# A change to a kernel

A Trainium2 kernel in raw Bass. Each change is traced through the code before it is run; then its result is given, and at the end why.

## The inputs

From the reference program:

~~~python
D_MODEL = 1024
BATCH = 1
SEQ = 1024
DEPTH = 2
DEC_BATCH = 8
DEC_SEQ = 16
PAST_LEN = 256
CHUNK = 64
HGRN_BLOCK = 16
N_AB = (DEPTH + 1) // 2
N_C = DEPTH // 2
H_A = 8
HD_A = 64
W_A = H_A * HD_A
LORA_W = 64
LORA_A = 64
LORA_G = 128
A_COLS = 3 * W_A + LORA_W + LORA_A + LORA_G
A_SPLITS = (W_A, 2 * W_A, 3 * W_A, 3 * W_A + LORA_W, 3 * W_A + LORA_W + LORA_A)
LNX_EPS = 64e-5
H_B = 16
HD_B = 64
W_B = H_B * HD_B
G_B = 2
N_B = 128
CONV_W = 4
XBC = W_B + 2 * G_B * N_B
B_COLS = W_B + XBC + H_B
IN_AB = A_COLS + B_COLS
MIX_AB = W_A + W_B
H_C = 8
DK_C = 128
DV_C = 128
W_C = H_C * DK_C
IN_C = 4 * W_C
D_FF = -(-8 * D_MODEL // (3 * 256)) * 256
kernel_name = 'rwkv7_mamba2_hgrn2_streaming_encoder_step'
~~~

The reference program's inputs, by name, type and shape:

~~~text
x_prompt: float32 [1, 1024, 1024]
x_sample: float32 [8, 16, 1024]
state_rwkv: float32 [8, 1, 8, 64, 64]
state_rwkv_shift: float32 [8, 1, 1792]
state_ssm: float32 [8, 1, 16, 64, 128]
state_conv: float32 [8, 1, 3, 1536]
state_hgrn: float32 [8, 1, 8, 128, 128]
c_prompt: float32 [1, 1024]
c_sample: float32 [8, 1024]
norm_mix_w: float32 [2, 1024]
norm_ffn_w: float32 [2, 1024]
norm_out_w: float32 [1024]
ada_w: float32 [2, 1024, 6144]
ada_b: float32 [2, 6144]
w_in_ab: float32 [1, 1024, 4368]
w_out_ab: float32 [1, 1536, 1024]
mu_a: float32 [1, 1792]
w0: float32 [1, 512]
w2: float32 [1, 64, 512]
a0: float32 [1, 512]
a2: float32 [1, 64, 512]
g2: float32 [1, 128, 512]
k_k: float32 [1, 512]
k_a: float32 [1, 512]
r_k: float32 [1, 8, 64]
lnx_w: float32 [1, 512]
lnx_b: float32 [1, 512]
conv_w: float32 [1, 4, 1536]
conv_b: float32 [1, 1536]
dt_bias: float32 [1, 16]
a_log: float32 [1, 16]
d_skip: float32 [1, 16]
norm_b_w: float32 [1, 1024]
w_in_c: float32 [1, 1024, 4096]
w_out_c: float32 [1, 1024, 1024]
lb_param: float32 [1, 1024]
norm_c_w: float32 [1, 1024]
w_gate: float32 [2, 1024, 2816]
w_up: float32 [2, 1024, 2816]
w_down: float32 [2, 2816, 1024]
~~~

## The kernel

This version passes the check below. Parts that the changes do not touch are left out, as marked.

~~~python
import math
from contextlib import ExitStack, contextmanager
import concourse.bass as bass
from concourse import mybir
F32 = mybir.dt.float32
F32R = mybir.dt.float32r
ACT = mybir.ActivationFunctionType
ALU = mybir.AluOpType
ds = bass.ds
P = 128
D = 1024
KD = D // P
TP = 1024
NS, LS = 8, 16
T = TP + NS * LS
SHIFTS = 10
NT = T // P
# ... lines 18 to 38 left out
IN_AB = 4368
NAB = IN_AB // P
IN_C = 4096
NC_ = IN_C // P
HALO = 3
# ... lines 44 to 57 left out
class Phase:
# ... lines 59 to 70 left out
    def sems(self, names):
        new = [self.nc.alloc_semaphore(f"{self.name}_{n}") for n in names.split()]
        self.own_sems += new
        return new
    def block(self):
        return self.ctx.enter_context(self.nc.Block())
def prologue(nc, g, A):
    KS = 2
    PER = KD // KS
    with Phase(nc, "pro") as ph:
# ... lines 81 to 94 left out
        (step, params_in, cond_in, states_in, silu_done, cond_T, params_T, conv_T, first_out, x_T, x_out,
         pm_zero, k_done, rows_out, turned, mod_done, summed, squared) = ph.sems(
            "step params_in cond_in states_in silu_done cond_T params_T conv_T first_out x_T x_out "
            "pm_zero k_done rows_out turned mod_done halves_summed squared")
        x_in = ph.sems(" ".join(f"x_in{t}" for t in range(NT)))
        w_in = ph.sems(" ".join(f"w_in{n}" for n in range(PER)))
# ... lines 101 to 115 left out
        def _(act):
# ... lines 117 to 123 left out
            nc.scalar.activation(sc_rows[:, :], c_rows[:, :], ACT.Silu).then_inc(silu_done, 1)
# ... lines 125 to 145 left out
        def _(pool):
            n = [0]
            def then(ins):
                ins.then_inc(step, 1)
                n[0] += 1
                pool.wait_ge(step, n[0])
# ... lines 152 to 159 left out
            then(nc.gpsimd.memset(g.blockmask[:, :], 1.0))
            keep(g.blockmask[:, :], 0, 1, [[-BLK, NB]])
            keep(g.blockmask[:, :], BLK - 1, -1, [[BLK, NB]])
# ... lines 163 to 203 left out
        def _(pe):
# ... lines 205 to 219 left out
            pe.wait_ge(silu_done, 1)
# ... lines 221 to 265 left out
    at = quad * 16
# ... lines 267 to 271 left out
    at = ROW_A["norm_ffn_w" if which else "norm_mix_w"] + layer * KD
    nc.vector.scalar_tensor_tensor(g.scale[:, layer, which, :, :], g.modcol(layer, 3 * which + 1), 1.0,
                                   bc(g.colA[:, at:at + KD], 2, SEQS), ALU.add, ALU.mult)
class Later:
    RING = 2
    def __init__(self, nc, g, ph, zeroed, turned, rows, slots, first, room):
        self.nc, self.g, self.acc, self.acc_turned, self.rows = nc, g, zeroed, turned, rows
        self.w = room.rearrange("p (r n) -> p r n", r=self.RING)
        self.step_in = ph.sems(" ".join(f"ada_in{i}" for i in range(self.RING)))
        self.pm_zero, self.step_done, self.rows_out, self.turned, self.mod_done = ph.sems(
# ... lines 282 to 337 left out
class Ring:
    def __init__(self, nc, g, ph, kt):
# ... lines 340 to 344 left out
        names = ph.sems("raw_in0 raw_in1 hi_half0 hi_half1 split0 split1 mult0 mult1 used0 used1 held half_split0 half_split1")
        self.raw_in, self.hi_half, self.split, self.mult, self.used = (names[i:i + 2] for i in range(0, 10, 2))
        self.held, self.half_split = names[10], names[11:]
    def load(self, sp, s, u, kt, src, at, cols=P):
        if is_zero(s) and u == 0:
            return
        at = reg(sp, at)
# ... lines 352 to 365 left out
    def split_step(self, pool, s, u, kt, cols=P, by_half=False, others=False):
# ... lines 367 to 372 left out
        pool.sem_inc(self.held, 1)
        if not is_zero(s):
            pool.wait_ge(self.mult[u], s)
            pool.sem_inc(self.held, 1)
# ... lines 377 to 391 left out
    def multiply(self, pe, s, u, kt, xH, xL, before=None, rows=P, wide=False, by_half=False, ks=None, passed=None):
# ... lines 393 to 407 left out
    def products(self, u, kt, ks, chunks, xH, xL, before=None, rows=P, wide=False, passed=None):
# ... lines 409 to 449 left out
def project_gates(nc, g, weights):
# ... lines 451 to 461 left out
    with Phase(nc, "in_c") as ph:
# ... lines 463 to 470 left out
        (parked, biased, act_done0, act_done1, weighted, abs_done, log_exp, log_ln, key_arg, keys_done, log_done,
         stored0, stored1, keys_stored, log_stored, sums_done) = ph.sems(
# ... lines 473 to 483 left out
        def _(sp):
# ... lines 485 to 489 left out
            def to_pT(row, ap, signal):
                sp.dma_start(g.pT[row * P:(row + 1) * P, HALO:HALO + T], ap).then_inc(signal, 16)
# ... lines 492 to 508 left out
            for j in range(n_pairs):
# ... lines 510 to 515 left out
                if j == half + HC + 1:
# ... lines 517 to 519 left out
                    sp.dma_start(g.late_first[:, :, :],
                                 g.pT[3 * HC * P:5 * HC * P, HALO:HALO + P].rearrange("(j p) c -> p j c", p=P)
# ... lines 522 to 526 left out
        def _(pool):
            n = [0]
            def then(ins):
                ins.then_inc(sums_done, 1)
                n[0] += 1
                pool.wait_ge(sums_done, n[0])
# ... lines 533 to 554 left out
            def set_row_half():
                pairs = g.blockmask[:, :].rearrange("p (i e) -> p i e", e=2)
                then(nc.gpsimd.tensor_tensor(g.row_half[:, :], pairs[:, 0, :], pairs[:, 1, :], ALU.add))
                then(nc.gpsimd.tensor_tensor(g.row_half[:, :], g.row_half[:, :], pairs[:, 2, :], ALU.add))
                then(nc.gpsimd.tensor_tensor(g.row_half[:, :], g.row_half[:, :], pairs[:, 3, :], ALU.add))
# ... lines 560 to 572 left out
            for j in range(1, n_pairs):
                m.pool_group(pool, j, lambda: sums_of_pair(j))
# ... lines 575 to 580 left out
        def _(act):
# ... lines 582 to 606 left out
            for j in range(1, n_pairs):
# ... lines 608 to 610 left out
                if kind(i, 0) == FORGET:
                    if i == half:
                        nc.scalar.preload_act_table_set("natural_log_exp_and_others")
# ... lines 614 to 676 left out
class GatedAdd:
    def __init__(self, nc, g, ph, ring, gate, sq):
        self.nc, self.g, self.ring, self.gate, self.sq = nc, g, ring, gate, sq
        self.tmp = ph.sb("tmp", [P, 2, NS * LS])
        self.added, self.sq_done, self.sum_done = ph.sems("added sq_done sum_done")
# ... lines 682 to 685 left out
        two = 2 * CH
# ... lines 687 to 709 left out
def mixer_out(nc, g, weights, parts, gate, name, following, states_out, x_in, room=None):
    parked = g.hidden
    kt = max(parts)
    with Phase(nc, name) as ph:
# ... lines 714 to 717 left out
        hi_done, lo_done, passed = ph.sems("hi_done lo_done passed")
# ... lines 719 to 802 left out
class Mixed:
    def __init__(self, nc, g, ph, layer, which, groups, out1, out2, room, room2, tail=True, rstd=None, ms=None):
# ... lines 805 to 809 left out
        self.S = ph.sb("S", [P, 2, HALF, P])
# ... lines 811 to 819 left out
        (self.raw1_in, self.raw2_in, self.b_hi, self.t_hi, self.h_hi, self.b_lo, self.t_lo, self.h_lo, self.diff_half,
         self.diff_set, self.ms_step, self.samples_ready, self.sq_done, self.sums_mm, self.ln_done, self.rstd_done) = ph.sems(
            "raw1_in raw2_in b_hi t_hi h_hi b_lo t_lo h_lo diff_half "
            "diff_set ms_step samples_ready sq_done sums_mm ln_done rstd_done")
        self.a11_hi, self.a12_hi, self.s1_hi, self.s2_hi, self.s4_hi, self.a22_hi, self.s3_hi, self.a21_hi = ph.sems(
            "a11_hi a12_hi s1_hi s2_hi s4_hi a22_hi s3_hi a21_hi")
        self.a11_lo, self.a12_lo, self.s1_lo, self.s2_lo, self.s4_lo, self.a22_lo, self.s3_lo, self.a21_lo = ph.sems(
            "a11_lo a12_lo s1_lo s2_lo s4_lo a22_lo s3_lo a21_lo")
        self.s1_set, self.s2_set, self.s4_set, self.s3_set = ph.sems("s1_set s2_set s4_set s3_set")
        (self.p1_mm, self.p2_mm, self.p5_mm, self.p6_mm, self.p3_mm, self.p7_mm, self.p4_mm, self.far1a_mm, self.far1_mm,
         self.far2b_mm, self.far2_mm) = ph.sems("p1_mm p2_mm p5_mm p6_mm p3_mm p7_mm p4_mm far1a_mm far1_mm far2b_mm far2_mm")
        (self.p1_copied, self.u2_copied, self.u3_copied, self.c11_done, self.c12_half, self.c12_done, self.c22_done,
         self.c21_done, self.near1, self.near2, self.far1_out, self.far2_out, self.far1_added, self.far2_added) = ph.sems(
# ... lines 833 to 848 left out
        tt, S = self.nc.gpsimd.tensor_tensor, self.S
# ... lines 850 to 858 left out
        tt, S = self.nc.gpsimd.tensor_tensor, self.S
# ... lines 860 to 864 left out
        copy, at = self.nc.scalar.copy, CH - NS * LS
# ... lines 866 to 870 left out
        low, S = self.low, self.S
# ... lines 872 to 882 left out
    def pool_group(self, pool, j, meanwhile=None):
        low, S = self.low, self.S
        pool.wait_ge(self.raw1_in, 16 * j)
        low(pool, 2, self.A11, self.a11_hi, j + 1, self.a11_lo)
        if meanwhile:
            meanwhile()
        low(pool, 3, self.A12, self.a12_hi, j + 1, self.a12_lo)
        self.sums(pool, j)
        low(pool, 0, S[:, 0], self.s1_hi, j + 1, self.s1_lo)
        low(pool, 1, S[:, 1], self.s2_hi, j + 1, self.s2_lo)
        self.differences(pool, j)
        low(pool, 2, S[:, 1], self.s4_hi, j + 1, self.s4_lo)
        low(pool, 3, self.A22, self.a22_hi, j + 1, self.a22_lo)
        low(pool, 0, S[:, 0], self.s3_hi, j + 1, self.s3_lo)
        low(pool, 1, self.A21, self.a21_hi, j + 1, self.a21_lo)
# ... lines 898 to 909 left out
    def far(self, slot, bank, half, first, before=None):
# ... lines 911 to 927 left out
        mixed(3, BY, B21, before=lambda k: pe.wait_ge(self.b_lo, HALF + k + 1)).then_inc(self.p2_mm, 1)
        pe.wait_ge(self.samples_ready, 1)
        far(2, BFAR1, 0, True, before=lambda k: pe.wait_ge(self.h_lo, k + 1)).then_inc(self.far1a_mm, 1)
        far(3, BFAR1, 1, False, before=lambda k: pe.wait_ge(self.h_lo, HALF + k + 1)).then_inc(self.far1_mm, 1)
# ... lines 932 to 937 left out
        mixed(2, BZ, T1, before=lambda k: pe.wait_ge(self.t_lo, k // 2 + 1)).then_inc(self.p5_mm, 1)
# ... lines 939 to 944 left out
        mixed(2, BV, B22, before=lambda k: pe.wait_ge(self.b_lo, 2 * HALF + k + 1)).then_inc(self.p3_mm, 1)
        pe.wait_ge(self.c11_done, 1)
        mixed(0, BY, T4, before=lambda k: pe.wait_ge(self.t_lo, 5 + k // 2)).then_inc(self.p4_mm, 1)
# ... lines 948 to 1005 left out
        nc, g, high, S = self.nc, self.g, self.high, self.S
# ... lines 1007 to 1069 left out
        high, S = self.high, self.S
# ... lines 1071 to 1113 left out
        tt, ms, at = self.nc.vector.tensor_tensor, self.ms, CH - NS * LS
# ... lines 1115 to 1150 left out
        v, tt = self.out[0][:, CH:2 * CH], self.nc.vector.tensor_tensor
# ... lines 1152 to 1162 left out
        tt, out = self.nc.vector.tensor_tensor, self.out[1]
# ... lines 1164 to 1171 left out
        tt, out, bank = self.nc.vector.tensor_tensor, self.out[n], (BFAR1, BFAR2)[n]
# ... lines 1173 to 1179 left out
class FirstMixed(Mixed):
    def __init__(self, nc, g, ph, groups):
# ... lines 1182 to 1188 left out
        (self.sh_zero, self.sh_done, self.sh_rows, self.sh_turned, self.sh_summed, self.sh_mod, self.shift_hi, self.shift_lo,
         self.ms_lo) = ph.sems("shift_zero shift_products shift_rows shift_turned shift_summed shift_mod shift_hi shift_lo ms_lo")
# ... lines 1191 to 1207 left out
        mixed(3, BY, B21, before=lambda k: pe.wait_ge(self.b_lo, HALF + k + 1)).then_inc(self.p2_mm, 1)
# ... lines 1209 to 1228 left out
        mixed(2, BZ, T1, before=lambda k: pe.wait_ge(self.t_lo, k // 2 + 1)).then_inc(self.p5_mm, 1)
# ... lines 1230 to 1235 left out
        mixed(2, BV, B22, before=lambda k: pe.wait_ge(self.b_lo, 2 * HALF + k + 1)).then_inc(self.p3_mm, 1)
        pe.wait_ge(self.c11_done, 1)
        mixed(0, BY, T4, before=lambda k: pe.wait_ge(self.t_lo, 5 + k // 2)).then_inc(self.p4_mm, 1)
# ... lines 1239 to 1242 left out
        nc, g, high, S, at = self.nc, self.g, self.high, self.S, CH - NS * LS
# ... lines 1244 to 1305 left out
        tt, ms, at = nc.vector.tensor_tensor, self.ms, CH - NS * LS
# ... lines 1307 to 1343 left out
def project_mixers(nc, g, A):
    N, rest = NAB // 2, IN_AB % P
    LONG = HALO + TP + NS * (HALO + LS)
    OUT = LONG - HALO
    RWKV, GATE, XBC_ = range(0, NA), range(JZ, JX), range(JX, NAB)
    plain = NA - (NXBC - len(GATE))
    sequence = list(RWKV)[:plain] + [n for pair in zip(XBC_, list(RWKV)[plain:] + list(GATE)) for n in pair]
    two = 2 * CH
    count_to = lambda tiles, p: sum(n in tiles for n in sequence[:p])
    not_gate = list(RWKV) + list(XBC_)
    with Phase(nc, "in_ab") as ph:
        m = FirstMixed(nc, g, ph, N)
# ... lines 1356 to 1364 stand in the diff
        seq = lambda ap, at: ap[:, at:at + NS * (HALO + LS)].rearrange("p (s c) -> p s c", c=HALO + LS)
        samples = lambda ap: ap[:, TP:T].rearrange("p (s t) -> p s t", t=LS)
        tile_at = lambda j, u: sequence[2 * j + u]
        is_gate = lambda j, u: tile_at(j, u) in GATE
        def taken_before(p):
            before = [q for q in range(p % 2, p, 2) if sequence[q] in not_gate]
            return count_to(not_gate, before[-1] + 1) if before else 0
        first_rooms = g.spare[:, 0:T], m.middle
        REST_BANKS = (BV, BFAR1, BX)
        rest_cols, rest_bias = cols[0:rest, 1, 0:T], cols[0:rest, 1, T:T + SHIFTS]
        both, rest_room = 32 + rest, work[0:rest, 1, 0:T + SHIFTS]
        def near_of(j, u):
            return (out[:, u, 0:two] if is_gate(j, u) else cols[:, u, HALO:HALO + two])
# ... lines 1378 to 1383 left out
        def _(sp):
            src = A["w_in_ab"][0].rearrange("(k p) n -> p k n", p=P)
            columns = lambda j, u: src[:, :, tile_at(j, u) * P:(tile_at(j, u) + 1) * P]
            def store(p):
# ... lines 1388 to 1390 left out
                elif n in XBC_:
                    sp.wait_ge(silu_done, count_to(XBC_, p + 1))
                else:
                    sp.wait_ge(biased, p + 1)
                sp.dma_start(g.pT[n * P:(n + 1) * P, HALO:HALO + T], out[:, u, :]).then_inc(stored[u], 16)
# ... lines 1396 to 1402 left out
            for j in range(1, N):
# ... lines 1404 to 1409 left out
                else:
                    sp.wait_ge(m.s3_set, N)
                    sp.dma_start(g.raw[:, 0, :, 0:rest], src[:, :, NAB * P:IN_AB]).then_inc(rest_in, 16)
# ... lines 1413 to 1418 left out
            for sem in stored:
                sp.wait_ge(sem, 16 * NA // 2)
            columns_, w2, g2 = first_of_rwkv(g)
            sp.dma_start(columns_, columns_of(g, 0, NA, 0)).then_inc(g.columns_in, 16)
            sp.dma_start(w2[0:64, :], A["w2"][0]).then_inc(g.lora_in, 16)
            sp.dma_start(w2[64:128, :], A["a2"][0]).then_inc(g.lora_in, 16)
            sp.dma_start(g2, A["g2"][0]).then_inc(g.lora_in, 16)
# ... lines 1426 to 1433 stand in the diff
        def _(pool):
            n = [0]
            def then(ins):
                ins.then_inc(masks, 1)
                n[0] += 1
                pool.wait_ge(masks, n[0])
            def keep(view, base, mult, pattern):
# ... lines 1441 to 1469 left out
                keep(v, BLK - 1, -1, [[BLK, NB], [0, BLK]])
            def set_whole():
                then(nc.gpsimd.memset(g.notafter128, 1.0))
                keep(g.notafter128, 0, -1, [[1, P]])
                then(nc.gpsimd.memset(g.after128, 1.0))
                keep(g.after128, -1, 1, [[-1, P]])
            masks_of_pair = {3: set_reset, 4: set_ones64, 5: lambda: set_upto(g.before, 1), 6: lambda: set_upto(g.notafter, 0),
# ... lines 1477 to 1483 stand in the diff
                                        m.WH[:, 2 + h, :, 0:rest].bitcast(F32), ALU.subtract).then_inc(rest_lo, 1)
            pool.wait_ge(small_in, 64)
        @block.tensor
        def _(pe):
            m.pe_first(pe)
            for j in range(1, N):
                m.pe_group(pe, j, lambda n: later.multiply(pe, 3 * j + n))
            pe.wait_ge(rest_lo, 2)
# ... lines 1492 to 1494 left out
            for c, halves in enumerate(of_chunk):
# ... lines 1496 to 1504 left out
                ins.then_inc(rest_mm, 1)
        @block.scalar
        def _(act):
# ... lines 1508 to 1513 left out
            def add_bias_of(j, u):
# ... lines 1515 to 1521 left out
                before = seq(cols[:, u], HALO + TP)[:, :, 0:HALO]
                if n in RWKV:
                    copy(before[:, :, HALO - 1], g.shiftT[:, n, :]).then_inc(copied, 1)
                else:
                    copy(before, g.convT[:, n - JX, :].rearrange("p (s c) -> p s c", c=TAIL)).then_inc(copied, 1)
                v = cols[:, u, HALO:HALO + TP]
                nc.scalar.activation(v, v, ACT.Identity, bias=bias[:, u, 0:1]).then_inc(biased, 1)
            def put(p):
# ... lines 1530 to 1537 left out
                nc.scalar.activation(samples(out[:, u]), seq(work[:, u], HALO + TP)[:, :, 0:LS], ACT.Silu,
                                     bias=g.colB[:, at:at + 1]).then_inc(silu_done, 1)
# ... lines 1540 to 1567 left out
            act.wait_ge(rest_in, 16)
            def rest_high(h):
                copy(m.WH[:, 2 + h, :, 0:rest], g.raw[:, 0, h * HALF:(h + 1) * HALF, 0:rest]).then_inc(rest_hi, 1)
            act.wait_ge(m.p3_mm, N)
            rest_high(0)
            take_u3(N - 1)
            act.wait_ge(m.p4_mm, N)
# ... lines 1575 to 1580 stand in the diff
            rstd = m.rstd
            def far_of(j, u):
                bank, out_done, added = ((BFAR1, m.far1_out, m.far1_added), (BFAR2, m.far2_out, m.far2_added))[u]
                dve.wait_ge((m.far1_mm, m.far2_mm)[u], j + 1)
                if j:
                    dve.wait_ge(biased, 2 * (j - 1) + u + 1)
                if is_gate(j, u):
# ... lines 1588 to 1590 left out
                else:
                    if j:
                        dve.wait_ge(taken, taken_before(2 * j + u))
                    v = seq(cols[:, u], HALO + TP)[:, :, HALO:]
                    tt(cols[:, u, HALO + two:HALO + TP], acc[:, bank, 0:TP - two], rstd[:, two:TP], ALU.mult)
# ... lines 1596 to 1607 left out
            def place_first(u):
# ... lines 1609 to 1611 left out
                nc.vector.tensor_copy(cols[:, u, HALO + two:HALO + TP], far[:, 0:TP - two])
                tt(seq(cols[:, u], HALO + TP)[:, :, HALO:], far[:, TP - two:CH].rearrange("p (s t) -> p s t", t=LS),
                   bc(bias[:, u, 1:SEQS], 2, LS), ALU.add).then_inc((m.far1_added, m.far2_added)[u], 1)
                tt(cols[:, u, HALO:HALO + two], room, rstd[:, 0:two], ALU.mult).then_inc((m.near1, m.near2)[u], 1)
# ... lines 1616 to 1624 left out
            def tails(p):
                u = p % 2
                v = cols[:, u, TP:TP + SEQS * (HALO + LS)].rearrange("p (s c) -> p s c", c=HALO + LS)[:, :, 0:TAIL]
                nc.vector.tensor_copy(g.tails[:, sequence[p], :].rearrange("p (s c) -> p s c", c=TAIL), v).then_inc(taken, 1)
            def mix(p):
# ... lines 1630 to 1633 left out
                tt(work[:, u, HALO:LONG], cols[:, u, HALO - 1:LONG - 1], cols[:, u, HALO:LONG], ALU.subtract
# ... lines 1635 to 1637 left out
                stt(out[:, u, 0:TP], work[:, u, HALO:HALO + TP], mu, cols[:, u, HALO:HALO + TP], ALU.mult, ALU.add)
                stt(samples(out[:, u]), seq(work[:, u], HALO + TP)[:, :, HALO:], mu,
                    seq(cols[:, u], HALO + TP)[:, :, HALO:], ALU.mult, ALU.add).then_inc(mixed_, 1)
            def convolve(p):
                i, u, nth = sequence[p] - JX, p % 2, count_to(XBC_, p)
                if sequence[p - 2] in XBC_:
                    dve.wait_ge(silu_done, count_to(XBC_, p - 1))
# ... lines 1645 to 1678 left out
            dve.sem_inc(spare_free, 1)
# ... lines 1680 to 1695 left out
            for c in range(NCH):
                n = CH + (SHIFTS if c == NCH - 1 else 0)
                at = slice(c * CH, c * CH + n)
                dve.wait_ge(rest_mm, c + 1)
                nc.vector.tensor_copy(rest_room[:, at], acc[32:both, REST_BANKS[c], 0:n]).then_inc(rest_step, 1)
                dve.wait_ge(rest_step, 2 * c + 1)
                tt(rest_room[:, at], rest_room[:, at], acc[0:rest, REST_BANKS[c], 0:n], ALU.add).then_inc(rest_step, 1)
                dve.wait_ge(rest_step, 2 * c + 2)
                tt(rest_cols[:, c * CH:(c + 1) * CH], rest_room[:, c * CH:(c + 1) * CH], rstd[0:rest, c * CH:(c + 1) * CH], ALU.mult)
            nc.vector.tensor_copy(rest_bias, rest_room[:, T:T + SHIFTS]).then_inc(rest_step, 1)
            dve.wait_ge(rest_step, 2 * NCH + 1)
            nc.vector.tensor_scalar(rest_cols[:, 0:TP], rest_cols[:, 0:TP], rest_bias[:, 0:1], None, ALU.add)
            v = samples(rest_cols)
            tt(v, v, bc(rest_bias[:, 1:SEQS], 2, LS), ALU.add).then_inc(rest_taken, 1)
def ffn(nc, g, A, layer, following=None):
# ... lines 1711 to 1715 left out
    with Phase(nc, f"ffn{layer}") as ph:
# ... lines 1717 to 1723 left out
        silu_done, multiplied, hidden_done, stored = ph.sems("silu_done multiplied hidden_done stored")
        (u_in0, u_in1, u_hi, u_lo, down_in0, down_in1, down_hi, down_lo, down_mm, down_used, added, squared, sum_done) = ph.sems(
# ... lines 1726 to 1730 left out
        two = 2 * CH
# ... lines 1732 to 1781 left out
        def _(pool):
            m.pool_first(pool)
            for j in range(1, N):
                m.pool_group(pool, j)
# ... lines 1786 to 1829 left out
        def _(act):
            def silu(j):
# ... lines 1832 to 1834 left out
                nc.scalar.activation(gated[:, TP:T], gated[:, TP:T], ACT.Silu).then_inc(silu_done, 1)
# ... lines 1836 to 1868 left out
        def _(dve):
            tt, stt = nc.vector.tensor_tensor, nc.vector.scalar_tensor_tensor
            def multiply(j):
                dve.wait_ge(silu_done, j + 1)
# ... lines 1873 to 1931 left out
def write_y(nc, g, weight, y_prompt, y_sample):
    with Phase(nc, "out") as ph:
# ... lines 1934 to 1940 left out
        w_in, sq_done, sum_done, summed, ln_done, rstd_done, turned, scaled = ph.sems(
            "w_in sq_done sum_done summed ln_done rstd_done turned scaled")
        outs = ph.sems("out0 out1 out2 out3")
# ... lines 1944 to 1948 left out
        def _(act):
            nc.scalar.preload_act_table_set("natural_log_exp_and_others")
# ... lines 1951 to 1999 left out
    def at(self, n, k=None):
# ... lines 2001 to 2008 left out
    def wait(self, sem, n=1, k=None):
# ... lines 2010 to 2017 left out
def held(tn, waited, sem, n=1, k=None):
    tn.wait(sem, n, k)
    tn.eng.sem_inc(waited, 1)
# ... lines 2021 to 2023 left out
def rwkv_tiles(nc, g, A, S, S_samples):
    with Phase(nc, "rwkv") as ph:
# ... lines 2026 to 2063 left out
        mask_e = ph.sb("mask_e", [P, 2])
# ... lines 2065 to 2069 left out
        (loaded1, lora_in, lora_mm, sig_done, a_done,
         gl_done, kk_done, kk2_done, ss_mm, kk_max, kk_ln, kinv_done, kkn_done, c_done, cprev_done, exps_done, am1, am2,
         kmod_done, ba_done, rk1, rk_done, dec_done, ar_done, tilde_done, bonus_mm, bonus_done) = ph.sems(
            "loaded1 lora_in lora_mm sig_done a_done "
            "gl_done kk_done kk2_done ss_mm kk_max kk_ln kinv_done kkn_done c_done cprev_done exps_done am1 am2 "
            "kmod_done ba_done rk1 rk_done dec_done ar_done tilde_done bonus_mm bonus_done")
        (masks_done, gram_mm, A_mm, gram_k_mm, gram_out, A_out, gram_k_out, T0_done, S1_mm, S1_out, S2_mm, S2_out,
# ... lines 2077 to 2079 left out
         out_done, states_set, RT_mm, RT_out, e_done, gl_mm, rows_in, rows_mm, states_in, v_copied, keys_done) = ph.sems(
# ... lines 2081 to 2084 left out
            "out_done states_set RT_mm RT_out e_done gl_mm rows_in rows_mm states_in v_copied keys_done")
# ... lines 2086 to 2097 left out
        @block.sync
        def _(sp):
            src = g.pT[0:NA * P, :].rearrange("(j p) c -> p j c", p=P)
            for b in range(NS):
                sp.dma_start(loaded_rows[:, b, :].rearrange("v (h k) -> v h k", k=HDA),
                             A["state_rwkv"][b, 0].rearrange("h v k -> v h k")).then_inc(rows_in, 16)
            for u in range(1, NT):
# ... lines 2105 to 2110 stand in the diff
            def flat4(ap):
                return ap.rearrange("p a j c -> p (a j c)")
            def take_U(c, s):
                act.wait_ge(U_mm, 2 * c + s + 1)
                copy(Ut[sub(s), :, :, :].rearrange("p a j c -> p (a j c)"), bank[sub(s), 6, :]).then_inc(U_done, 1)
            def take_squares(t):
                for q in range(2):
# ... lines 2118 to 2156 left out
            def exps(u):
# ... lines 2158 to 2162 left out
                if u:
                    act.wait_ge(dec_done, u)
# ... lines 2165 to 2190 left out
                nc.scalar.activation(flat(sq[:, :, :]), bank[:, 7, :], ACT.Ln, bias=g.eps[:, 2:3], scale=1.0 / HDA
                                     ).then_inc(var_ln, 1)
                act.wait_ge(var_ln, c + 1)
                nc.scalar.activation(sq[:, :, :], sq[:, :, :], ACT.Exp, scale=-0.5).then_inc(rs_done, 1)
            def bias(u):
                act.wait_ge(bonus_done, u + 1)
                for j in range(PAIRS):
# ... lines 2198 to 2204 stand in the diff
                    take_squares(t)
                if 0 <= c < LAST:
                    take_U(c, 0)
                if 0 <= t <= LAST:
                    take_powers(t)
                if u <= LAST:
                    gates_in(u)
# ... lines 2212 to 2219 left out
                if u <= LAST:
                    take_gl(u)
                    rate_gate(u)
                    nc.scalar.preload_act_table_set("natural_log_exp_and_others")
# ... lines 2224 to 2246 left out
                if u < LAST:
                    nc.scalar.preload_act_table_set("sigmoid_and_others")
        @block.gpsimd
        def _(pool):
            tt, copy = nc.gpsimd.tensor_tensor, nc.gpsimd.tensor_copy
            n = [0]
            def then(ins):
                ins.then_inc(masks_done, 1)
                n[0] += 1
                pool.wait_ge(masks_done, n[0])
# ... lines 2257 to 2262 left out
                then(nc.gpsimd.memset(v, 1.0))
                for base, mult in ((-h, 1), (2 * h - 1, -1)):
                    then(nc.gpsimd.affine_select(out=v, in_=v, compare_op=ALU.is_ge, fill=0.0, base=base,
                                                 pattern=[[-2 * h * mult, P // (2 * h)], [0, h]],
                                                 channel_multiplier=mult))
                for s in range(2):
                    then(copy(mask_A[sub(s), i, :], scr[sub(s), sub(s)]))
# ... lines 2270 to 2276 stand in the diff
                then(copy(mask_16[sub(s), 1, :], g.notafter[at]))
                then(copy(mask_b[sub(s), 0, :], g.before[at]))
                then(copy(mask_b[sub(s), 1, :], g.notafter128[at]))
# ... lines 2280 to 2290 stand in the diff
            def gates(u):
                pool.wait_ge(a_done, u + 1)
                pool.wait_ge(loaded[u % 2], 16 * (u // 2) + 16)
                tt(kmod[:, :, :], a_[:, :, :], bc(col("k_a"), 2, P), ALU.mult).then_inc(am1, 1)
                pool.wait_ge(am1, u + 1)
                tt(kmod[:, :, :], kmod[:, :, :], bc(one_minus_ka[:, :], 2, P), ALU.add).then_inc(am2, 1)
                pool.wait_ge(am2, u + 1)
                tt(kmod[:, :, :], kmod[:, :, :], k_(u), ALU.mult).then_inc(kmod_done, 1)
# ... lines 2299 to 2310 stand in the diff
            nc.vector.memset(S[:, 0, :, :], 0.0).then_inc(S_done, 1)
            def mask_grams(t, first):
                b = t % 2
                mb, mk = (mask_16, mask_16) if t == LAST else (mask_b, mask_k)
                if first:
                    for q in range(2):
                        dve.wait_ge(gram_mm, t + 1)
                        tt(gram_b[:, b, q, :, :, :].rearrange("p j a c -> p j (a c)"),
# ... lines 2319 to 2344 left out
            def new_state(c, s):
# ... lines 2346 to 2349 left out
                dve.wait_ge(dec_done, c + 1)
# ... lines 2351 to 2370 left out
            def tilde(u):
# ... lines 2372 to 2375 left out
                dve.wait_ge(ba_done, u + 1)
# ... lines 2377 to 2398 left out
            def sample_states():
# ... lines 2400 to 2405 left out
                for q in range(2):
                    ins = tt(U_e[:, q], bc(Ut[:, q, :, :], 2, 2), bc(bc(mask_e[:, :], 1, PAIRS), 3, HDA), ALU.mult)
                ins.then_inc(e_done, 1)
            def sample_new_states(first, last):
                dve.wait_ge(dec_done, NT)
# ... lines 2411 to 2416 left out
            def sample_V():
                dve.wait_ge(tok_done, NT)
                for j in range(PAIRS):
                    ins = tt(V_e[:, j], bc(v_tok[:, LAST % 2, j, :, :], 2, 2),
                             bc(bc(mask_e[:, :], 1, 2), 3, HDA), ALU.mult)
                ins.then_inc(e_done, 1)
            dve.wait_ge(states_set, 1)
            for t in range(-1, NT + 1):
                c, u = t - 1, t + 1
                back, mid, front = 0 <= c < LAST, 0 <= t <= LAST, u <= LAST
                if t == 0:
                    dve.wait_ge(states_set, 2)
# ... lines 2429 to 2477 left out
        def _(pe):
# ... lines 2479 to 2588 left out
            def turn_and_cross(t, level, prev, done):
                T = lambda q: pw[:, q, 2, :, :]
# ... lines 2591 to 2795 left out
def between(nc, g, A, rw_S, rw_S_samples, early, decays, shift_out, conv_out):
    with Phase(nc, "between") as ph:
# ... lines 2798 to 2806 left out
        (dt_in, y_done, abs_done, ea, e_done, l_done, dt_done,
         dtT, tok_done, seq_done, dec_mm, seq_mm, piece, even_out, odd_out, stored) = ph.sems(
# ... lines 2809 to 2811 left out
        tok, dec, dec_seq = decays.tok, decays.dec, decays.dec_seq
# ... lines 2813 to 2826 left out
        def _(sp):
            sp.dma_start(dt_raw, g.pT[NAB * P:NAB * P + HB, HALO:HALO + T]).then_inc(dt_in, 16)
            early(sp, range(NS // 2))
        @block.scalar
        def _(act):
            nc.scalar.preload_act_table_set("natural_log_exp_and_others")
# ... lines 2833 to 2858 left out
        def _(dve):
# ... lines 2860 to 2878 left out
            tt(la_seq[:, :, :], bc(tok[:, 1, NTP, :], 1, NB), bc(g.blockmask[:, :], 2, HB), ALU.mult).then_inc(seq_done, 1)
# ... lines 2880 to 2928 left out
        at = ({"start": 0, "end": NT, "whole": 2 * NT}[kind] + t) * HB
        return self.dec[:, at:at + HB]
def first_mixers_of(nc, g, A, rwkv_out, shift_out, conv_out, ssm_out):
    with ExitStack() as outer:
# ... lines 2933 to 2937 left out
        S, S_samples = keep("mb_S", [P, 2, WB]), keep("mb_S_samples", [P, NS, WB])
        decays = Decays(nc, g, outer)
        xbc = keep("mb_xbc", [P, 2, NXBC, P])
        zt = keep("mb_zt", [P, KB, P])
        first_x, second_x, first_z, states_in0, states_in1 = (
            nc.alloc_semaphore(f"mb_{name}") for name in ("first_x", "second_x", "first_z", "states_in0", "states_in1"))
        states_in = (states_in0, states_in1)
        def early(sp, sequences):
            if sequences[0] == 0:
                sp.dma_start(xbc[:, 0, :, :], columns_of(g, JX, NAB, 0)).then_inc(first_x, 16)
                sp.dma_start(xbc[:, 1, :, :], columns_of(g, JX, NAB, 1)).then_inc(second_x, 16)
# ... lines 2949 to 2952 left out
        between(nc, g, A, rw_S, rw_S_samples, early, decays, shift_out, conv_out)
        mamba_tiles(nc, g, A, S, S_samples, decays, shared, xbc, zt, early, (first_x, second_x, first_z), states_in, rwkv_out, ssm_out,
                    first_of(A["w_out_ab"][0], kt=6))
def columns_of(g, j0, j1, t):
    at = slice(HALO + t * P, HALO + (t + 1) * P)
    return g.pT[j0 * P:j1 * P, :].rearrange("(j p) c -> p j c", p=P)[:, :, at]
def mamba_tiles(nc, g, A, S, S_samples, decays, shared, xbc, zt, early, firsts, states_in, rwkv_out, ssm_out, following):
    with Phase(nc, "mamba") as ph:
# ... lines 2961 to 2976 left out
        mask_e = ph.sb("mask_e", [P, 2])
# ... lines 2978 to 2980 left out
        (x_in0, x_in1, z_in, mask_set, RL_done, xT, xd_done, CB_mm, CB_done, B_out, seg_mm, seg_out, att_done, xde_done,
         inter_mm, intra_mm, y1_done, y2_done, st_mm, S_scaled, S_done, yT, skip_done, yz_done, sq_done, ss_mm, var_ln,
         rs_done, out_done, Ce_done, xde_split, seq_scaled, seq_T, seq_in, last_T, last_out) = ph.sems(
# ... lines 2984 to 2986 left out
        first_RL, rwkv_stored = ph.sems("first_RL rwkv_stored")
        first_rows, sample_rows = state_rows_of(g)
        stored = ph.sems("out0 out1 out2")
# ... lines 2990 to 3001 left out
        def _(sp):
# ... lines 3003 to 3009 left out
            for u in range(1, NT):
                if u >= 2:
                    sp.wait_ge(skip_done, u - 1)
                    sp.wait_ge(inter_mm, u - 1)
                    sp.dma_start(xbc[:, u % 2, :, :], columns_of(g, JX, NAB, u)).then_inc(x_in[u % 2], 16)
# ... lines 3015 to 3028 left out
        def _(act):
            nc.scalar.preload_act_table_set("natural_log_exp_and_others")
            def spread_decays(u, half):
# ... lines 3032 to 3034 left out
                for h in range(half * GH, half * GH + GH):
                    ins = nc.scalar.activation(RL[:, h, :], mask[:, :], ACT.Identity, scale=decays.tok[:, 1, u, h:h + 1])
# ... lines 3037 to 3096 left out
        def _(pool):
            tt = nc.gpsimd.tensor_tensor
            pairs = g.blockmask[:, :].rearrange("p (i e) -> p i e", e=2)
            tt(mask_e[:, :], pairs[:, 0, :], pairs[:, 1, :], ALU.add).then_inc(mask_set, 1)
            for i in range(2, 4):
                pool.wait_ge(mask_set, i - 1)
                tt(mask_e[:, :], mask_e[:, :], pairs[:, i, :], ALU.add).then_inc(mask_set, 1)
# ... lines 3104 to 3113 left out
        def _(dve):
            tt, stt = nc.vector.tensor_tensor, nc.vector.scalar_tensor_tensor
            for h in range(GH, HB):
                ins = nc.vector.tensor_scalar(RL[:, h, :], g.notafter128[:, :], decays.tok[:, 1, 0, h:h + 1], None, ALU.mult)
            ins.then_inc(first_RL, 1)
            nc.vector.memset(S[:, 0, :], 0.0).then_inc(S_done, 1)
            def inter(t):
# ... lines 3121 to 3123 left out
                for i in range(2):
                    ins = tt(by_head(y_tok[:, i * BANK:(i + 1) * BANK]), by_head(bank[:, 2 + i, :]),
                             bc(decays.of("start", t)[:, heads(i)], 2, HDB), ALU.mult)
# ... lines 3127 to 3140 left out
            def weigh(u):
# ... lines 3142 to 3145 left out
                for i in range(2):
                    ins = tt(xd[:, heads(i), :], by_head(bank[:, 4 + i, :]), bc(decays.tok[:, 0, u, heads(i)], 2, HDB),
# ... lines 3148 to 3156 left out
            def scale_state(t):
                tt(by_head(S[:, (t + 1) % 2, :]), by_head(S[:, t % 2, :]), bc(decays.of("whole", t), 2, HDB), ALU.mult
# ... lines 3159 to 3179 left out
            def to_end(u):
# ... lines 3181 to 3183 left out
                tt(xde[:, :, :], xd[:, :, :], bc(decays.of("end", u), 2, HDB), ALU.mult).then_inc(xde_done, 1)
# ... lines 3185 to 3190 left out
            def split_rows():
# ... lines 3192 to 3194 left out
                for e in range(2):
                    ins = nc.vector.tensor_scalar(xde_e[:, e, :], xde[:, :, :].rearrange("p h q -> p (h q)"),
                                                  mask_e[:, e:e + 1], None, ALU.mult)
                ins.then_inc(xde_split, 1)
            def scale_sequence(b):
                v = by_head(S_samples[:, b, :])
                tt(v, v, bc(decays.dec_seq[:, b, :], 2, HDB), ALU.mult).then_inc(seq_scaled, 1)
# ... lines 3202 to 3394 left out
def hgrn(nc, g, A, out_p, out_s, following):
    with Phase(nc, "hgrn") as ph:
# ... lines 3397 to 3405 left out
        S = arr("S", 2)
# ... lines 3407 to 3414 left out
        far, mask_e = far_room[:, :], g.row_half
# ... lines 3416 to 3420 left out
        (loaded0, loaded1, late_in, lf_low, lfT, lf_out, vT, v_out, X_mm, E_done,
         krem_done, dec_done, Qe_done, KQ_done, kT, k_out, gram0, gram_far, gram_mm, att0, att_far, att_out,
         H_mm, S_done, o_mm, o_done, osq_done, ss_mm, var1, rs_done, normed, out_done, Ve_done, seq_new,
         Qodd_done, inter_mm, inter_out, near_set, att_done, cleared, kept_p, kept_a, far_set, sums_set) = ph.sems(
            "loaded0 loaded1 late_in lf_low lfT lf_out vT v_out X_mm E_done "
            "krem_done dec_done Qe_done KQ_done kT k_out gram0 gram_far gram_mm att0 att_far att_out "
            "H_mm S_done o_mm o_done osq_done ss_mm var1 rs_done normed out_done Ve_done seq_new Qodd_done inter_mm inter_out near_set att_done cleared kept_p kept_a far_set sums_set")
        loaded = (loaded0, loaded1)
        gate_in = ph.sems("gate_in0 gate_in1")
        seq_in0, seq_in1, seq_in2, seq_in3, seq_out, S_out = ph.sems("seq_in0 seq_in1 seq_in2 seq_in3 seq_out S_out")
# ... lines 3431 to 3434 left out
        two = lambda ap, i: ap[:, 4 * i:4 * i + 4, :].rearrange("p h c -> p (h c)")
# ... lines 3436 to 3460 left out
        def _(sp):
            src = g.pT[0:5 * HC * P, :].rearrange("(j p) c -> p j c", p=P)
            for u in range(NT):
                cols = slice(u * P + HALO, u * P + HALO + P)
# ... lines 3465 to 3502 left out
        def _(act):
            copy = nc.scalar.copy
            def decays(t, j, first, last):
                if (t or j == 2) and first == 0:
                    if j == 0:
                        act.wait_ge(gram_mm, 4 * (t - 1) + 1)
                    elif j == 1:
                        act.wait_ge(gram_mm, 4 * t)
                    else:
                        act.wait_ge(kT, t + 1)
                        act.wait_ge(Qe_done, t + 1)
                        act.wait_ge(gram_far, 3 * t + 1)
                n = len(groups_of(t)[j])
                out = E[:, (len(GROUPS) * t + j) % 2, 0:n].rearrange("p s h c -> p h s c")
                for p2 in range(first, last):
                    act.wait_ge(X_mm, NP * t + PAIRS_ * j + p2 + 1)
                    b = p2 % 2 * 2
                    nc.scalar.activation(out[:, 2 * p2:2 * p2 + 2],
                                         bank[:, b:b + 2, 0:n * P].rearrange("p h (s c) -> p h s c", c=P),
                                         ACT.Exp).then_inc(E_done, 1)
# ... lines 3523 to 3544 left out
            def keep(h):
                act.wait_ge(inter_mm, ORDER.index(h) + 1)
                act.wait_ge(dec_done, NT)
# ... lines 3548 to 3551 left out
            nc.scalar.preload_act_table_set("natural_log_exp_and_others")
            for t in range(-1, NT + 1):
                c, u = t - 1, t + 1
                mid, front = 0 <= t <= LAST, u <= LAST
                if mid:
                    decays(t, 1, 0, 2)
# ... lines 3558 to 3563 left out
                if mid:
                    decays(t, 1, 2, PAIRS_)
# ... lines 3566 to 3568 left out
                if mid and t < LAST:
                    decays(t, 2, 0, PAIRS_)
                if t == LAST:
                    act.wait_ge(inter_mm, HC)
                    act.wait_ge(dec_done, NT)
# ... lines 3574 to 3576 left out
                if front:
                    take_lf(u)
                    take_v(u)
                    decays(u, 0, 0, PAIRS_)
        @block.gpsimd
        def _(pool):
# ... lines 3583 to 3594 left out
            for h in range(HC):
                ins = nc.gpsimd.tensor_tensor(V_e[:, h], bc(v_tok[:, LAST % 2, h, :], 1, 2), bc(mask_e[:, :], 2, P),
                                              ALU.mult)
            ins.then_inc(Ve_done, 1)
            pool.wait_ge(dec_done, NT)
# ... lines 3600 to 3603 left out
        def _(dve):
# ... lines 3605 to 3609 left out
            def end_keys(t):
# ... lines 3611 to 3617 left out
                nc.vector.tensor_copy(dec[:, :, 0:P // blk],
                                      E_cum.rearrange("p h (b c) -> p h b c", c=blk)[:, :, :, blk - 1]
                                      ).then_inc(dec_done, 1)
# ... lines 3621 to 3684 left out
            def new_state(t):
                dve.wait_ge(H_mm, t + 1)
                dve.wait_ge(dec_done, t + 1)
# ... lines 3688 to 3930 left out
                    exponents(u, 1, 0, 2)
                if mid:
                    outputs(t)
def allocate(nc, g, ctx):
    def sb(name, shape):
        return ctx.enter_context(nc.sbuf_tensor(name, shape, F32))
    g.xT = sb("xT", [P, KD, T])
# ... lines 3938 to 3943 stand in the diff
    g.rows_out, g.seq_out = nc.alloc_semaphore("last_rows_out"), nc.alloc_semaphore("last_states_out")
    g.ident = sb("ident", [P, P])
    g.ones = sb("ones", [P, P])
    g.eps = sb("eps", [P, 3])
    g.blockmask = sb("blockmask", [P, NB])
    g.level_mask = sb("level_mask", [P, 5, P])
    g.colA = sb("colA", [P, P])
# ... lines 3951 to 3955 left out
def allocate_first_mixers(nc, g, ctx):
# ... lines 3957 to 3961 left out
        n, at = math.prod(shape), used[0]
# ... lines 3963 to 3965 left out
    g.cols, g.work = place(2, TP + SEQS * (HALO + LS)), place(2, HALO + TP + NS * (HALO + LS))
    g.projected, g.ada_rows = place(2, T), place(GW)
    g.reset = place(4 * P)
    g.ones64, g.before, g.notafter, g.after, g.notafter128, g.after128 = (place(P) for _ in range(6))
# ... lines 3970 to 3972 left out
    g.tails = sb("tails", [P, NAB, SEQS * TAIL])
    g.spare = sb("spare", [P, 2 * QW])
def build(nc, A, outs):
# ... lines 3976 to 3978 left out
    with ExitStack() as ctx:
        g.pT = nc.dram_tensor("pT", [5 * HC * P, HALO + T], F32).ap()
# ... lines 3981 to 3984 left out
        g.shift_in = nc.alloc_semaphore("shift_in")
# ... lines 3986 to 4036 left out
~~~

## The check

Each version is built for the chip and then run in the instruction-level simulator with its race detector on. The run must end, and the outputs must be finite and agree with the reference within bounds. A version can fail by a data race, a semaphore race, a deadlock, NaN or inf, wrong values, a read of memory that it has not written, or a refusal by the build. The simulator fills memory that was never written with NaN and refuses most reads of bytes that still belong to an earlier tile.

## Change 1, to the kernel above

~~~diff
--- before.py
+++ after.py
@@ -1356,9 +1356,9 @@
         acc, bias, cols, work, out = m.acc, m.bias, g.cols, g.work, g.projected
         later = Later(nc, g, ph, acc[:, BSUM, :], acc[:, BSUM + 1, :], g.ada_rows, 3 * N, 6, g.spare[:, :])
         (parked, stored0, stored1, cleared, spare_free, small_in, masks, copied, biased, mixed_, taken, shifted, tap, conv_done,
-         silu_done, rest_in, rest_hi, rest_lo, rest_mm, rest_out, rest_step, rest_taken) = ph.sems(
+         silu_done, rest_in, rest_hi, rest_lo, rest_mm, rest_step, rest_taken) = ph.sems(
             "parked stored0 stored1 cleared spare_free small_in masks copied biased mixed tails_taken shifted tap conv_done "
-            "silu_done rest_in rest_hi rest_lo rest_mm rest_out rest_step rest_taken")
+            "silu_done rest_in rest_hi rest_lo rest_mm rest_step rest_taken")
         stored = (stored0, stored1)
         block = ph.block()
         ada = A["ada_w"].rearrange("l (k p) n -> p l k n", p=P)
@@ -1426,8 +1426,7 @@
             store(2 * N - 2)
             store(2 * N - 1)
             sp.wait_ge(rest_taken, 1)
-            sp.dma_start(g.pT[NAB * P:IN_AB, HALO:HALO + T], rest_cols).then_inc(rest_out, 16)
-            sp.wait_ge(rest_out, 16)
+            sp.dma_start(g.pT[NAB * P:IN_AB, HALO:HALO + T], rest_cols).then_inc(g.rest_out, 16)
             for sem in stored:
                 sp.wait_ge(sem, 16 * N)
         @block.gpsimd
@@ -1477,7 +1476,9 @@
                              7: set_after, 8: set_whole}
             m.pool_first(pool)
             for j in range(1, N):
-                m.pool_group(pool, j, masks_of_pair.get(j))
+                m.pool_group(pool, j)
+                if j in masks_of_pair:
+                    masks_of_pair[j]()
             for h in range(2):
                 pool.wait_ge(rest_hi, h + 1)
                 nc.gpsimd.tensor_tensor(m.WH[:, 2 + h, :, 32:32 + rest], g.raw[:, 0, h * HALF:(h + 1) * HALF, 0:rest],
@@ -1575,6 +1576,7 @@
             rest_high(1)
             put(2 * N - 2)
             add_bias_of(N - 1, 1)
+            nc.scalar.preload_act_table_set("sigmoid_and_others")
         @block.vector
         def _(dve):
             tt, stt = nc.vector.tensor_tensor, nc.vector.scalar_tensor_tensor
@@ -2105,6 +2107,7 @@
                 if u >= 2:
                     sp.wait_ge(tok_mm, u - 1)
                 sp.dma_start(columns[u % 2][:, :, :], src[:, :, HALO + u * P:HALO + (u + 1) * P]).then_inc(loaded[u % 2], 16)
+            sp.wait_ge(g.rest_out, 16)
         @block.scalar
         def _(act):
             copy = nc.scalar.copy
@@ -2198,7 +2201,6 @@
                     ins = nc.scalar.activation(bonus[:, u % 3, j, :], bonus[:, u % 3, j, :], ACT.Identity,
                                                bias=col("lnx_b")[:, j:j + 1])
                 ins.then_inc(bias_done, 1)
-            nc.scalar.preload_act_table_set("sigmoid_and_others")
             for t in range(-1, NT + 1):
                 c, u = t - 1, t + 1
                 if 0 <= t <= LAST:
@@ -2270,7 +2272,7 @@
             pool.sem_inc(states_set, 1)
             then(nc.gpsimd.tensor_scalar(centring[:, :], g.ones64[:, :], -1.0 / HDA, None, ALU.mult))
             then(tt(centring[:, :], centring[:, :], g.ident[:, :], ALU.add))
-            for s in range(2):
+            def masks_of_half(s):
                 at = (sub(s), sub(s))
                 then(copy(eye[sub(s), :], g.ident[at]))
                 then(copy(mask_16[sub(s), 0, :], g.before[at]))
@@ -2280,11 +2282,11 @@
                 then(tt(mask_k[sub(s), 0, :], g.notafter128[at], g.ident[at], ALU.subtract))
                 then(copy(mask_k[sub(s), 1, :], g.notafter128[at]))
                 then(copy(mask_A[sub(s), 0, :], g.after[at]))
-            pairs = g.blockmask[:, :].rearrange("p (i e) -> p i e", e=2)
-            then(tt(mask_e[:, :], pairs[:, 0, :], pairs[:, 1, :], ALU.add))
-            then(tt(mask_e[:, :], mask_e[:, :], pairs[:, 2, :], ALU.add))
-            then(tt(mask_e[:, :], mask_e[:, :], pairs[:, 3, :], ALU.add))
-            pool.sem_inc(states_set, 1)
+            def mask_of_sequences():
+                pairs = g.blockmask[:, :].rearrange("p (i e) -> p i e", e=2)
+                then(tt(mask_e[:, :], pairs[:, 0, :], pairs[:, 1, :], ALU.add))
+                then(tt(mask_e[:, :], mask_e[:, :], pairs[:, 2, :], ALU.add))
+                then(tt(mask_e[:, :], mask_e[:, :], pairs[:, 3, :], ALU.add))
             def before_decay(u):
                 pool.wait_ge(c_done, u + 1)
                 tt(sig[:, :, :], c_[:, :, :], sig[:, :, :], ALU.subtract).then_inc(cprev_done, 1)
@@ -2299,12 +2301,22 @@
                 before_decay(u)
                 pool.wait_ge(kkn_done, u + 1)
                 tt(a_[:, :, :], kk[:, :, :], a_[:, :, :], ALU.mult).then_inc(ba_done, 1)
+            def decays(u):
                 pool.wait_ge(exps_done, u + 1)
                 blk = BLK if u == LAST else SUB
                 ends = dcum[:, :, :].rearrange("p j (b c) -> p j b c", c=blk)[:, :, :, blk - 1]
                 copy(dec[:, u % 3, :, 0:P // blk], ends).then_inc(dec_done, 1)
-            for u in range(NT):
+            masks_of_half(0)
+            gates(0)
+            pool.wait_ge(ba_done, 1)
+            masks_of_half(1)
+            pool.sem_inc(states_set, 1)
+            decays(0)
+            pool.wait_ge(dec_done, 1)
+            mask_of_sequences()
+            for u in range(1, NT):
                 gates(u)
+                decays(u)
         @block.vector
         def _(dve):
             tt, stt = nc.vector.tensor_tensor, nc.vector.scalar_tensor_tensor
@@ -3938,6 +3950,7 @@
     g.sumsq = sb("sumsq", [P, T])
     g.raw = sb("raw", [P, 2, KD, P])
     g.first_in, g.firsts = nc.alloc_semaphore("first_in"), 0
+    g.rest_out = nc.alloc_semaphore("first_rest_out")
     g.columns_in, g.lora_in = nc.alloc_semaphore("first_columns_in"), nc.alloc_semaphore("lora_weights_in")
     g.late_in, g.x_in = nc.alloc_semaphore("hgrn_in"), [nc.alloc_semaphore(f"parked_x_in{s}") for s in range(KD // 2)]
     g.x_in_ab = [nc.alloc_semaphore(f"first_parked_x_in{s}") for s in range(KD // 2)]
~~~

### Trace

1. Hunks in order.
   - in_ab semaphores: `rest_out` leaves both the name tuple and the name string.
   - in_ab SP tail: the store of `rest_cols` to `g.pT[NAB * P:IN_AB, ...]` now increments `g.rest_out`; its local wait goes.
   - in_ab Pool: the mask builders run after `m.pool_group(pool, j)` instead of inside it.
   - in_ab ScalarE tail: a `preload_act_table_set("sigmoid_and_others")` is added.
   - rwkv SP tail: `sp.wait_ge(g.rest_out, 16)` is added.
   - rwkv ScalarE: the preload before the tile loop goes.
   - rwkv Pool: the half masks become `masks_of_half(s)`, `mask_e` becomes `mask_of_sequences()`, and `gates` is split into `gates` and `decays`. The new order is half 0, `gates(0)`, half 1, `states_set`, `decays(0)`, `mask_e`, then u = 1 onward.
   - allocate: `g.rest_out = nc.alloc_semaphore("first_rest_out")`.

2. Names and counts for `rest_out`. The tuple and the string each lose one entry at the same position, between `rest_mm` and `rest_step`, so the pairing holds. `g.rest_out` is made in `allocate` beside `g.first_in`, which other phases already use across blocks. The alloc name "first_rest_out" differs from "in_ab_rest_out". The phase loses one semaphore and the globals gain one. It lies outside `own_sems`, so the phase's own list does not include it. One DMA adds 16, and one wait asks for 16; no other printed increment can meet that wait.

3. Does anything read the rest rows of `pT` before the new wait? The rows are 34*128 = 4352 to 4368. The rwkv loads use `src = g.pT[0:NA * P, :]`, which ends below the gate and xBC tiles. The printed consumer is in `between`: `sp.dma_start(dt_raw, g.pT[NAB * P:NAB * P + HB, HALO:HALO + T])`, with HB = 16 rows. It is issued by SP in a later phase, after the rwkv SP stream has passed `sp.wait_ge(g.rest_out, 16)`. The Trainium skill's DMA page says that a DMA reading what an earlier DMA wrote needs the earlier one's full semaphore count, and not just the same queue. That count is waited for. The DRAM read closes.

4. The source side: the DMA now reads `rest_cols = cols[0:rest, 1, 0:T]`, in `g.cols`, while rwkv may already run. Does rwkv write those bytes? `g.cols` comes from `place(...)` in `allocate_first_mixers(nc, g, ctx)`, the same carving that holds `g.ones64`, `g.before`, `g.notafter`, `g.after`, `g.notafter128` and `g.after128`, all but the last of which rwkv reads. So that room as a whole is not handed back at the phase end. Whether some rwkv tile is a view of `g.cols` is in left-out lines 2026 to 2063. The first tile's columns and LoRA weights (`first_of_rwkv(g)`) are loaded by SP before the rest store is issued, while vector writes to `rest_cols` are still due, and in the version that passes. So those views cannot overlap `rest_cols`. Nothing printed overlaps; a residue of doubt stays here.

5. Is the store still ordered after its producers? `sp.wait_ge(rest_taken, 1)` stands directly before it, and the last VectorE add carries `.then_inc(rest_taken, 1)`. The preceding `tensor_scalar` on columns 0:TP has no semaphore of its own, but it is earlier on the same strict FIFO engine, and neither line moved. Closed.

6. Masks in in_ab. Pairs 3 to 8 have builders and N = 17, so j runs 1 to 16 and each builder runs once. Inside `pool_group` the builder stood between `low(... self.A11 ...)` and `low(... self.A12 ...)`; now it follows `low(... self.A21 ...)` of the same pair. Does any engine wait for a mask in between? The signal is `masks`, counted by `n` and waited for by Pool itself in `then`. The count sequence 1, 2, 3... is unchanged, since builders keep their order. A builder waits for no other engine in the printed lines, so it only delays pair j+1's low halves, which consumers await by `j + 1` counts. `masks_of_pair[8]` ends well before Pool's last instructions, and rwkv reads come in the next phase. No cycle appears. `project_gates` still passes its callback, and `meanwhile=None` remains the default.

7. The table preload. It follows `add_bias_of(N - 1, 1)`, the last printed ScalarE call of in_ab, so no Silu is left afterward in that stream. The first rwkv iteration at t = -1 takes u = 0: `gates_in(0)`, then `rate_gate(0)`, and only then the preload of `natural_log_exp_and_others`. `first_mixers_of` reaches rwkv before `between`, whose own preload comes later. The ScalarE page warns that a missing function gives a wrong result without a fault, and that a back-end pass normally adds loads. Copy and Identity are filler in every set. Closed.

8. rwkv Pool at u = 0: can it deadlock? The first `pool.sem_inc(states_set, 1)` still precedes the centring masks, so `dve.wait_ge(states_set, 1)` is met before any gate. `masks_of_half(0)` depends on persistent constants only. `gates(0)` then waits for `a_done` 1, `loaded[0]` 16, `c_done` 1 and `kkn_done` 1. VectorE asks for the second increment only under `if t == 0: dve.wait_ge(states_set, 2)`, after the whole t = -1 trip, which carries the front work of u = 0. So the inputs to `gates(0)` do not sit behind the wait that Pool meets afterwards. If `tilde(0)` runs in that trip, its `ba_done` 1 comes from `gates(0)`, before half 1. A wait of PE or ScalarE on `states_set` 2 in left-out lines could alter this; none is printed.

9. `decays(0)`: it waits for `exps_done` 1. ScalarE's `exps(u)` has `if u: act.wait_ge(dec_done, u)`, so u = 0 does not wait for Pool's `dec`. For u = 1 it needs `dec_done` 1, which `decays(0)` supplies before `mask_of_sequences`. If VectorE reaches t = 0 first, it waits for `states_set` 2, now sent before `decays(0)`; neither `decays(0)` nor `mask_of_sequences()` depends on t = 0 work. `new_state` waits for `dec_done` c + 1, so 1 for the first state. For a middle u such as 4 the stream is `gates(4)`, `decays(4)`, the old body. For the last u = NT - 1 = 8, `dec_done` reaches 9 = NT, as `sample_new_states` asks. Counts hold.

10. Are the masks complete for their readers? `masks_done` is waited for after every operation. Half 0 (eye, mask_16, mask_b, mask_k, mask_A) and half 1 are both complete before the second `states_set`, and VectorE takes that at t = 0 before masking grams. Centring is earlier still. The GPSIMD page warns that successive Pool instructions are no barrier between its cores; each `then` waits, and `pool.wait_ge(ba_done, 1)` and `pool.wait_ge(dec_done, 1)` separate the gate work too. Each added tensor operand is an SBUF mask, so Pool meets no PSUM.

11. `mask_e` is now outside `states_set` 2. Its printed readers are `U_e` in `sample_states` and `V_e` in `sample_V`, the latter behind `tok_done` NT, which is not a Pool signal. Is there another order? Pool waits for the third add by `masks_done` before it enters `gates(1)`. VectorE's `tilde(1)` waits for `ba_done` 2, which only `gates(1)` raises. Tiles u = 1 to 8 all pass `tilde` before the last tile's sample work needs token data for u = 8, so VectorE has already observed a Pool increment later than the mask. The source `g.blockmask` is a tile of its own and is read again in `between`. The suspected race on `mask_e` closes.

12. Weighing. No printed line gives an unmet wait, an ambiguous increment or a late mask. The riskiest new access is the rest store reading `g.cols` into the rwkv phase: its DRAM result is closed by `sp.wait_ge(g.rest_out, 16)`, and its SBUF source stands clear of every printed rwkv write. The remaining possibility is an unprinted rwkv overlay on that room, which would be a data race. The forecast is a pass.

Verdict before the run: it passes the check (chance of passing: 77 in 100).

### Result

The version passed the check.

## Why change 1 passed

A near version failed with a data race:

~~~text
RaceCondition: Serialization hazard (Pool instruction with Q7 core 4 reading SBUF partitions 64-79 then Pool instruction with Q7 core 0 reading SBUF partitions 64-79): the earlier instruction is Pool instruction #287 and engine Pool is only synchronized with Pool instructions through #284 when the current instruction issues; two Q7 cores both reading, or both writing, the same 16 SBUF partitions at the same time can corrupt data and hang the Pool engine (seen on trn2 hardware). Make the Pool engine wait for the earlier instruction's completion before it issues the current one.
Earlier instruction:
[cut]
~~~

From that version to this one:

~~~diff
--- before.py
+++ after.py
@@ -1577,4 +1577,5 @@
             put(2 * N - 2)
             add_bias_of(N - 1, 1)
+            nc.scalar.preload_act_table_set("sigmoid_and_others")
         @block.vector
         def _(dve):
@@ -2201,5 +2202,4 @@
                                                bias=col("lnx_b")[:, j:j + 1])
                 ins.then_inc(bias_done, 1)
-            nc.scalar.preload_act_table_set("sigmoid_and_others")
             for t in range(-1, NT + 1):
                 c, u = t - 1, t + 1
@@ -2309,7 +2309,9 @@
             masks_of_half(0)
             gates(0)
+            pool.wait_ge(ba_done, 1)
             masks_of_half(1)
             pool.sem_inc(states_set, 1)
             decays(0)
+            pool.wait_ge(dec_done, 1)
             mask_of_sequences()
             for u in range(1, NT):
~~~

The risky place is Pool going from `gates(0)` to `masks_of_half(1)`. `gates(0)` works on whole tiles from partition 0, so core 4 reads partitions 64-79. The half-1 copy `then(copy(eye[sub(s), :], g.ident[at]))` starts at the upper half, so core 0 reads those same partitions. The rule, from the message: two Q7 cores must not both read, or both write, one group of 16 partitions at once, and Pool must wait for the earlier instruction.

In the near version nothing waited between them. The last operation of `gates(0)` that Pool waits for is the `am2` add; three follow unwaited, with `kmod_done`, `cprev_done` and `ba_done`. That agrees with "synchronized through #284" and earlier instruction #287, so #287 is likely the `ba_done` multiply; the message text is cut before naming it.

`pool.wait_ge(ba_done, 1)` closes it: each core takes its instructions in order, so completion of the last of the three on all cores covers the other two. In the kernel before change 1 all half masks preceded every gate, each waited for inside `then`.

`pool.wait_ge(dec_done, 1)` stands between `decays(0)` and `mask_of_sequences()`, both from partition 0; this message does not show it is needed, and its removal alone was not run. The moved preload is on ScalarE and does not touch the hazard.

On a chip. No chip run of this version is shown, and a pass in the simulator leaves that open.

The trace in hindsight. The forecast was right. Step 10 decided it: it quotes `pool.wait_ge(ba_done, 1)` as what separates the gate work from the masks. It rests on the GPSIMD page's stale-read warning, and does not reach the rule on two cores reading one group of partitions, nor the shift of core numbering at half 1. Step 12 ranks the rest store as riskiest; the near version broke in the Pool order instead.



Steps 4 and 8 name their left-out lines (2026 to 2063; `states_set` waits). Step 11's place for the sample work is also unprinted. The pass settles these for the check: no race over `g.cols`, no cycle through `states_set`, no late `mask_e`.

To carry over. When Pool work is reordered so that operands starting at partition 0 meet operands starting at a later partition, check that Pool waits for the earlier instruction's completion, even where both only read.
